# A change to a kernel

A Trainium2 kernel in raw Bass. Each change is traced through the code before it is run; then its result is given, and at the end why.

## The inputs

From the reference program:

~~~python
D_MODEL = 1024
BATCH = 1
SEQ = 1024
DEPTH = 1
DEC_BATCH = 1
DEC_SEQ = 64
PAST_LEN = 512
CHUNK = 64
Q_BLOCK = 128
H_FOX = 8
HD_FOX = 64
D_FOX = H_FOX * HD_FOX
D_CONV = 512
CONV_WIDTH = 31
CONV_STATE = CONV_WIDTH - 1
H_MEM = 4
HD_MEM = 128
D_MEM = H_MEM * HD_MEM
N_MEM = 256
N_BRANCH = 3
PEER_HEADS = 8
PEER_NKEYS = 128
PEER_N = PEER_NKEYS * PEER_NKEYS
PEER_DK = 256
PEER_TOPK = 16
PEER_TOK_BLOCK = 128
EPS = 1e-6
OFF_Q = 0
OFF_K = OFF_Q + D_FOX
OFF_V = OFF_K + D_FOX
OFF_F = OFF_V + D_FOX
OFF_GLU = OFF_F + H_FOX
OFF_MQ = OFF_GLU + 2 * D_CONV
OFF_G = OFF_MQ + D_MEM
IN_COLS = OFF_G + N_BRANCH * D_MODEL
kernel_name = 'fox_conformer_memory_peer_stream_step'
_drawn_inputs = setup_inputs
def setup_inputs(seed: int = 0) -> dict:
    key = jax.random.key(seed)
    ks = iter(jax.random.split(key, 40))
    def nrm(shape, scale):
        return jax.random.normal(next(ks), shape, jnp.float32) * scale
    def gain(shape):
        return 1.0 + nrm(shape, 0.05)
    L = DEPTH
    return {
        'x_prompt': nrm((BATCH, SEQ, D_MODEL), 1.0),
        'x_sample': nrm((DEC_BATCH, DEC_SEQ, D_MODEL), 1.0),
        'mem_prompt': nrm((BATCH, N_MEM, D_MODEL), 1.0),
        'cache_fox_k': nrm((L, DEC_BATCH, PAST_LEN, H_FOX, HD_FOX), 1.0),
        'cache_fox_v': nrm((L, DEC_BATCH, PAST_LEN, H_FOX, HD_FOX), 1.0),
        'cache_fox_logf': jax.nn.log_sigmoid(2.5 + nrm((L, DEC_BATCH, PAST_LEN, H_FOX), 0.5)),
        'cache_conv': nrm((L, DEC_BATCH, CONV_STATE, D_CONV), 0.5),
        'cache_mem_k': nrm((L, DEC_BATCH, N_MEM, H_MEM, HD_MEM), 1.0),
        'cache_mem_v': nrm((L, DEC_BATCH, N_MEM, H_MEM, HD_MEM), 1.0),
        'norm1_w': gain((L, D_MODEL)),
        'w_in': nrm((L, D_MODEL, IN_COLS), D_MODEL ** -0.5),
        'b_forget': 2.5 + nrm((L, H_FOX), 0.5),
        'fox_q_norm': gain((L, HD_FOX)),
        'fox_k_norm': gain((L, HD_FOX)),
        'w_fox_o': nrm((L, D_FOX, D_MODEL), D_FOX ** -0.5),
        'w_dw': nrm((L, CONV_WIDTH, D_CONV), CONV_WIDTH ** -0.5),
        'b_dw': nrm((L, D_CONV), 0.02),
        'conv_ln_w': gain((L, D_CONV)),
        'conv_ln_b': nrm((L, D_CONV), 0.02),
        'w_conv_o': nrm((L, D_CONV, D_MODEL), D_CONV ** -0.5),
        'mem_norm_w': gain((L, D_MODEL)),
        'w_mem_kv': nrm((L, D_MODEL, 2 * D_MEM), D_MODEL ** -0.5),
        'mem_q_norm': gain((L, HD_MEM)),
        'mem_k_norm': gain((L, HD_MEM)),
        'w_mem_o': nrm((L, D_MEM, D_MODEL), D_MEM ** -0.5),
        'w_out': nrm((L, D_MODEL, D_MODEL), D_MODEL ** -0.5),
        'norm2_w': gain((L, D_MODEL)),
        'peer_w_q': nrm((L, D_MODEL, PEER_HEADS * PEER_DK), D_MODEL ** -0.5),
        'peer_keys1': nrm((L, PEER_HEADS, PEER_NKEYS, PEER_DK // 2), (PEER_DK // 2) ** -0.5),
        'peer_keys2': nrm((L, PEER_HEADS, PEER_NKEYS, PEER_DK // 2), (PEER_DK // 2) ** -0.5),
        'peer_u': nrm((L, PEER_N, D_MODEL), D_MODEL ** -0.5),
        'peer_v': nrm((L, PEER_N, D_MODEL), 0.3),
    }
def setup_inputs(seed=0):
    import zlib
    import numpy as np
    out = dict(_drawn_inputs(seed))
    spreads = {}
    factors = {'cache_fox_logf': 21.532,
     'fox_q_norm': 4.113,
     'b_dw': 2.803,
     'conv_ln_b': 4.258,
     'mem_q_norm': 7.335}
    for name, (base, spread) in spreads.items():
        noise = np.random.default_rng([zlib.crc32(name.encode()), seed]).standard_normal(out[name].shape)
        drawn = base * np.exp(spread * noise) if base else spread * noise
        out[name] = __import__('jax').numpy.asarray(drawn.astype(out[name].dtype))
    for name, factor in factors.items():
        out[name] = (out[name] * factor).astype(out[name].dtype)
    return out
~~~

## The kernel

This version passes the check below. Parts that the changes do not touch are left out, as marked.

~~~python
from contextlib import ExitStack
import concourse.bass as bass
from concourse import mybir
F32 = mybir.dt.float32
F32R = mybir.dt.float32r
U32 = mybir.dt.uint32
ALU = mybir.AluOpType
ACT = mybir.ActivationFunctionType
AX = mybir.AxisListType.X
P = 128
D = 1024
KC = D // P
SEQ = 1024
NT = SEQ // P
SAM = 64
SAMPLE = NT
# ... lines 17 to 25 left out
NH, NK, TOPK = 8, 128, 16
# ... lines 27 to 93 left out
    def __init__(self, chunk, at, j=0):
        self.chunk, self.at, self.j = chunk, at, j
# ... lines 96 to 102 left out
        elif name in ("ga", "gb"):
# ... lines 104 to 110 left out
        before = groups[:i]
# ... lines 112 to 116 left out
def front(nc, io, scr, c, head_qT, head_kT):
# ... lines 118 to 124 left out
    with Phase(nc, "front") as p:
        xh, xl = (p.sb(f"x_T_{n}", [P, KC, SEQ + SAM], F32R) for n in ("upper", "lower"))
        wh, wl = ([p.sb(f"w_{n}{b}", [P, KC, BANK], F32R) for b in range(2)] for n in ("upper", "lower"))
        p.side = "right"
        raw = p.sb("w_raw", [P, KC, BANK])
        p.side = None
        fw, fh, fl = p.sb("f_w", [P, KC, HF]), p.sb("f_upper", [P, KC, HF], F32R), p.sb("f_lower", [P, KC, HF], F32R)
        y = p.sb("x_and_conv_y", [P, 2, CONV_OUT])
        x = [y[:, b, 0:D] for b in range(2)]
        with nc.sbuf_tensor("front_mem_T_upper", [P, KC, NMEM], F32R) as mh, nc.sbuf_tensor("front_mem_T_lower", [P, KC, NMEM], F32R) as ml:
# ... lines 135 to 165 left out
        s_raw, s_wh, s_wl = p.sems("w_in_sbuf", KC), p.sem("w_upper"), p.sem("w_lower")
# ... lines 167 to 199 left out
        with nc.Block() as block:
            @block.sync
            def _(sp):
# ... lines 203 to 205 left out
                def load_w(ci):
                    name = IN_CHUNKS[ci]
                    if ci:
                        sp.wait_ge(s_wl, S0 + KC * ci)
                    src = (io["w_mem_kv"][0, :, (name == "mv") * BANK:((name == "mv") + 1) * BANK] if name in ("mk", "mv")
                           else io["w_in"][0, :, column[name]:column[name] + BANK])
                    for k in range(KC):
# ... lines 213 to 232 left out
                def store(g):
                    if g.kind in ("copy", "gate"):
# ... lines 235 to 238 left out
                        elif g.chunk == "v":
                            dst = v_s if g.at == SAMPLE else v_p[g.at]
# ... lines 241 to 244 left out
                    elif g.chunk in ("k", "mk"):
                        sp.wait_ge(s_norm, S0 + g.norm + 1)
                        dst = mem_k[g.at] if g.chunk == "mk" else k_s if g.at == SAMPLE else k_p[g.at]
# ... lines 248 to 256 left out
                def store_norm_turned(g):
# ... lines 258 to 264 left out
                    else:
                        at = SEQ + PAST if g.at == SAMPLE else t0
# ... lines 267 to 284 left out
                def load_first():
# ... lines 286 to 289 left out
                    sp.wait_ge(s_wl, S0 + KC * len(IN_CHUNKS))
# ... lines 291 to 334 left out
            def _(pool):
# ... lines 336 to 342 left out
                for ci in range(len(IN_CHUNKS)):
# ... lines 344 to 346 left out
                    for k in range(KC):
                        pool.wait_ge(s_raw[k], S0 + 16 * (ci + 1))
                        pool.tensor_copy(wh[b][:, k, :], raw[:, k, :]).then_inc(s_wh, 1)
                        pool.wait_ge(s_wh, S0 + KC * ci + k + 1)
# ... lines 351 to 357 left out
            def _(pe):
# ... lines 359 to 361 left out
                def turn_x(xi):
# ... lines 363 to 366 left out
                    for k in range(KC):
# ... lines 368 to 379 left out
                def group(g):
# ... lines 381 to 387 left out
                    for k in range(KC):
                        if g.i == first[g.chunk] and g.kind != "f":
                            pe.wait_ge(s_wl, S0 + KC * ci + k + 1)
                        for m, (xpart, part) in enumerate((("upper", "upper"), ("upper", "lower"), ("lower", "upper"))):
                            xs = xh if xpart == "upper" else xl
                            if g.kind in ("ga", "gb", "f"):
# ... lines 394 to 397 left out
                                ins = pe.matmul(out, w, xs[:, k, t0:t0 + n], start=(k == 0 and m == 0), stop=(k == KC - 1 and m == 2))
                            else:
                                xi = NT + 1 + g.at if g.chunk in ("mk", "mv") else g.at
                                xs = turned_x(xi, xpart)
                                ins = pe.matmul(pC[0:g.rows, bank, :], xs[:, k, :], (wh if part == "upper" else wl)[b][:, k, :],
                                                start=(k == 0 and m == 0), stop=(k == KC - 1 and m == 2))
# ... lines 404 to 461 left out
            def _(act):
# ... lines 463 to 469 left out
                def upper(xi):
# ... lines 471 to 477 left out
                    for k in range(KC):
# ... lines 479 to 518 left out
                def keep_turned(ti, n):
                    act.wait_ge(s_turn, S0 + ti + 1)
                    if ti >= 2:
                        act.wait_ge(s_tout[ti % 2], S0 + 32 * (ti // 2))
                    act.activation(stage[:, ti % 2, :, 0:n], pT[:, turned_of(ti), :].rearrange("p (h t) -> p h t", t=P)[:, :, 0:n], ACT.Copy)\
                       .then_inc(s_turnk, 1)
# ... lines 525 to 530 left out
                for g in groups:
                    if g.i - TURN_LAG - 1 >= 0 and groups[g.i - TURN_LAG - 1].kind == "norm":
                        o = groups[g.i - TURN_LAG - 1]
                        keep_turned(turn_index[o.i], o.rows)
                    if 0 <= g.i - first["ga"] - 1 < CACHED:
                        keep_turned(MEMS + g.i - first["ga"] - 1, P)
# ... lines 537 to 539 left out
                for g in norm_groups[-TURN_LAG - 1:]:
                    keep_turned(turn_index[g.i], g.rows)
            @block.vector
            def _(dve):
# ... lines 544 to 552 left out
                def lower(xi):
# ... lines 554 to 556 left out
                    for k in range(KC):
# ... lines 558 to 681 left out
class Unit:
    def __init__(self, n):
# ... lines 684 to 689 left out
        sample = self.tile == SAMPLE
# ... lines 691 to 700 left out
        self.first, self.last = self.tile in (0, 4, SAMPLE), self.tile in (3, 7, SAMPLE)
# ... lines 702 to 705 left out
        self.at, self.cols = units[0].q_at, sum(v.rows for v in units)
# ... lines 707 to 711 left out
    step = -FOX_AHEAD
    for u in units:
        step = max(step, u.n - (FOX_AHEAD if u.fox else MEM_AHEAD))
        u.step, u.col_at = step, u.n % COLUMNS
        u.banks = [2 * (u.n % 2), 2 * (u.n % 2) + 1] if u.fox else [u.n % 4]
        u.slot, u.at = (u.n % PROBS, 0) if u.fox else (u.n // 2 % PROBS, u.n % 2 * BANK)
        before = units[:u.n]
# ... lines 719 to 728 left out
def blocks_at(n, spans):
    head, tile = n // (NT + 1), n % (NT + 1)
    now = []
    if 4 <= tile < SAMPLE and head < HF + HM:
        s = spans[3 * head]
        now.append((s, [b for b in range(len(s.blocks)) if b * 4 // len(s.blocks) == tile - 4]))
    for h, place in ((head, tile - SAMPLE), (head - 1, tile + 1)):
# ... lines 736 to 892 left out
                        if u.step + 1 == n:
                            scaled(u)
                    for u in units:
                        if u.step == n:
                            exps(u)
            @block.vector
            def _(dve):
                def maxes(u):
                    k = u.col_at
                    dve.wait_ge(s_scores, S0 + u.n + 1)
                    dve.wait_ge(s_exp, S0 + max(0, u.n - COLUMNS + 1))
                    if u.fox:
                        own = scores_of(u)[:, u.keys - u.rows:u.keys]
                        dve.tensor_tensor(own, own, c.causal[0:u.rows, 0:u.rows], ALU.add).then_inc(s_masked, 1)
                        dve.wait_ge(s_masked, S0 + u.n + 1)
                    dve.tensor_reduce(top[0:u.rows, k:k + 1], scores_of(u), AX, ALU.max, negate=True).then_inc(s_max, 1)
                def row_scale(u):
                    k = u.col_at
                    dve.wait_ge(s_exp, S0 + u.n + 1)
                    o = u.n - COLUMNS
                    if o >= FOX_UNITS:
                        dve.wait_ge(s_mscaled, S0 + o - FOX_UNITS + 1)
                    elif o >= 0:
                        dve.wait_ge(s_scaled, S0 + o + 1)
                    dve.reciprocal(inv[0:u.rows, k:k + 1], total[0:u.rows, k:k + 1]).then_inc(s_inv, 1)
                def out(s):
                    dve.wait_ge(s_sums, S0 + s.n + 1)
                    if s.fox:
                        mine = slice(s.b * DF, (s.b + 1) * DF)
                        dve.tensor_copy(foxT[mine, s.h // 2, s.at:s.at + s.cols], O[mine, s.n % 2, 0:s.cols]).then_inc(s_o, 1)
                    else:
                        dve.tensor_copy(memT[:, s.h, s.at:s.at + s.cols], O[:, s.n % 2, 0:s.cols]).then_inc(s_o, 1)
                for n in range(-FOX_AHEAD, END):
                    if 0 <= n < UNITS:
                        keep(dve, lambda dst, src: dve.tensor_copy(dst, src), units[n], 1)
                    for u in units:
                        if u.step + 1 == n:
                            row_scale(u)
                    for u in units:
                        if u.step == n:
                            maxes(u)
                    for s, some in blocks_at(n, spans):
                        if len(s.blocks) - 1 in some:
                            out(s)
U_RING, V_RING = 8, 8
GROUP = 4
# ... lines 939 to 945 stand in the diff
def tile_of(n):
    return min(n // (NH * TOPK), SAMPLE)
def head_of(n):
    if n < NH * TOPK * NT:
        return n // TOPK, n % TOPK
    n -= NH * TOPK * NT
    return NH * NT + n // (TOPK // 2), n % (TOPK // 2)
def head_end(H):
    return TOPK * (H + 1) if H < NH * NT else NH * TOPK * NT + TOPK // 2 * (H - NH * NT + 1)
def tile_end(t):
    return head_end(NH * (t + 1) - 1)
class Weights:
    def __init__(self, phase, name, source):
        self.source, self.pieces = source, source.shape[0] // P
        self.buf = phase.sb(name, [P, self.pieces, source.shape[1]])
        self.ready = phase.sem(f"{name}_in_sbuf")
    def load(self, sp):
        for k in range(self.pieces):
            sp.dma_start(self.buf[:, k, :], self.source[k * P:(k + 1) * P, :]).then_inc(self.ready, 16)
    def wait(self, eng):
        eng.wait_ge(self.ready, S0 + 16 * self.pieces)
class Late:
    def __init__(self, nc, io, p, first_head):
        self.p = p
        sb = p.sb
        self.h2, self.h2T, self.x2 = sb("h2", [P, D]), sb("h2_T", [P, KC, P]), [sb("x2_0", [P, D])]
        self.keysT = sb("keys_T", [P, 2 * NH, NK])
        self.stats, self.mv, self.std, self.rstd = sb("ln_stats", [P, 6]), sb("ln_mean_var", [P, 2]), sb("ln_std", [P, 1]), sb("ln_scale", [P, 1])
        self.ss, self.root, self.inv = sb("x2_sum", [P, 1]), sb("x2_root", [P, 1]), sb("x2_scale", [P, 1])
        self.idx, self.g = sb("expert_idx", [P, HEADS_AHEAD, TOPK], U32), sb("expert_gate", [P, HEADS_AHEAD, TOPK])
        self.twins = sb("twin_identity", [P, SAM])
        self.twin_idx, self.twin_g = sb("twin_idx", [P, HEADS_AHEAD, TOPK // 2], U32), sb("twin_gate", [P, HEADS_AHEAD, TOPK // 2])
        self.dots, self.gl, self.wt = (sb(n, [P, COLS]) for n in ("dots", "gelu", "weights"))
        self.qs, self.qT = sb("q", [P, 2 * NK]), sb("q_T", [P, 2, P])
        self.top, self.topi, self.topf = sb("side_top", [P, 2, TOPK]), sb("side_idx", [P, 2, TOPK], U32), sb("side_idx_f", [P, 2, TOPK])
        self.hot = sb("one_hot", [P, 2 * TOPK * TOPK])
        self.best, self.pos = sb("best", [P, TOPK]), sb("best_pos", [P, TOPK], U32)
        self.split, self.splitf = sb("pos_split", [P, 2, TOPK], U32), sb("pos_split_f", [P, 2, TOPK])
        self.pick, self.iota = sb("picked", [P, 2 * TOPK]), sb("iota", [P, TOPK])
        self.ebias, self.ex, self.esum, self.einv = sb("exp_bias", [P, 1]), sb("exps", [P, TOPK]), sb("exp_sum", [P, 1]), sb("exp_scale", [P, 1])
        with Lent(nc, None) as lent:
            self.foxT, self.memT = lent.sb("fox_T", [P, DC // P, SEQ + SAM]), lent.sb("mem_T", [P, HM, SEQ + SAM])
            lent.sem = p.sem
            self.w_branch = {n: Weights(lent, f"w_{n}_o", io[f"w_{n}_o"][0]) for n in ("fox", "mem", "conv")}
        self.u = [sb(f"u_rows{k}", [P, D]) for k in range(U_RING)]
        self.v = [sb(f"v_rows{k}", [P, D]) for k in range(V_RING)]
        self.x2.append(sb("x2_1", [P, D]))
        self.mT, self.gain = sb("merged_T", [P, KC, P]), sb("norm2_gain", [P, D])
# ... lines 994 to 998 left out
        half = NH // 2 * 2 * NK
        self.w_out = Weights(p, "w_out", io["w_out"][0])
        self.w_q = [Weights(p, "w_q_low", io["peer_w_q"][0][:, 0:half])]
        with Lent(nc, "right") as lent:
# ... lines 1003 to 1005 left out
            self.mT0, self.gain0 = lent.sb("merged_T_0", [P, KC, P]), lent.sb("norm2_gain_0", [P, D])
        self.w_q.append(Weights(p, "w_q_high", io["peer_w_q"][0][:, half:2 * half]))
def merge_and_experts(nc, io, scr, c, L, p):
# ... lines 1009 to 1012 left out
    cand, crest = hot[:, 0:TOPK * TOPK], hot[:, TOPK * TOPK:]
# ... lines 1014 to 1040 left out
    with nc.Block() as block:
        @block.sync
        def _(sp):
            def load_y(t):
                n, at = TILE_ROWS[t], SEQ + HIST if t == SAMPLE else t * P
                sp.wait_ge(s_yturn, S0 + max(0, t - 1))
                sp.dma_start(y[t % 2][:, :, 0:n], scr["y"].rearrange("j p t -> p j t")[:, :, at:at + n]).then_inc(s_yin[t % 2], 16)
            def load_gates(r):
                t, br = r // 3, r % 3
                if t <= SAMPLE:
# ... lines 1051 to 1053 left out
            def load_x(t):
                halves = [io["x_sample"][0]] * 2 if t == SAMPLE else [x_p[t, 0:SAM, :], x_p[t, SAM:P, :]]
# ... lines 1056 to 1058 left out
            for s, (name, dst) in enumerate((("peer_keys1", h2), ("peer_keys2", x2[0]))):
                sp.dma_start(dst[:].rearrange("p (h d) -> p h d", h=NH), io[name][0].rearrange("h k d -> k h d")).then_inc(s_keys, 16)
            load_gates(0)
            load_gates(1)
            load_y(1)
            L.w_out.load(sp)
            sp.dma_start(L.gain0[:], io["norm2_w"][0].partition_broadcast(P)).then_inc(s_gain, 16)
            L.w_q[0].load(sp)
            sp.wait_ge(s_kturn, S0 + NH)
            load_x(0)
            for t in range(NT + 1):
                n = TILE_ROWS[t]
                for br in range(3):
                    load_gates(3 * t + br + 2)
                if t + 2 <= SAMPLE:
                    load_y(t + 2)
                if t:
                    sp.wait_ge(s_merged, S0 + t + 1)
                    sp.dma_start(scr["m"][t, 0:n, :], m[t % 2][0:n, :]).then_inc(s_mout[t % 2], 16)
                if t == SAMPLE:
                    sp.dma_start(scr["m"][t, n:P, :], m[t % 2][0:n, :]).then_inc(s_mout[t % 2], 16)
            sp.wait_ge(s_mout[0], S0 + 16 * (NT // 2 + 1))
            sp.wait_ge(s_mout[1], S0 + 16 * (NT // 2))
            def load_merged(t):
                sp.wait_ge(s_hturn, S0 + t)
                sp.wait_ge(s_place, S0 + t)
                sp.dma_start(h2[:], scr["m"][t]).then_inc(s_m, 16)
            load_merged(1)
            L.w_q[1].load(sp)
            sp.dma_start(gain[:], io["norm2_w"][0].partition_broadcast(P)).then_inc(s_gain, 16)
            load_x(1)
            for t in range(1, NT):
                load_merged(t + 1)
                sp.wait_ge(s_y, S0 + t)
                sp.dma_start(y_p[t - 1], x2[(t - 1) % 2][:]).then_inc(s_yout, 16)
                sp.wait_ge(s_yout, S0 + 16 * t)
                load_x(t + 1)
            sp.wait_ge(s_y, S0 + NT)
            sp.dma_start(y_p[NT - 1], x2[(NT - 1) % 2][:]).then_inc(s_yout, 16)
            sp.wait_ge(s_y, S0 + NT + 1)
            sp.dma_start(io["y_sample"][0], x2[SAMPLE % 2][0:SAM, :]).then_inc(s_yout, 16)
            sp.wait_ge(s_yout, S0 + 16 * (NT + 1))
        @block.gpsimd
        def _(pool):
            pool.iota(iota[:], pattern=[[1, TOPK]], base=0, channel_multiplier=0,
                      allow_small_or_imprecise_dtypes=True).then_inc(s_iota, 1)
            pool.wait_ge(s_prod, S0 + HALVES)
# ... lines 1106 to 1112 stand in the diff
                        if H >= NH * NT:
                            pool.wait_ge(s_tidx, S0 + 2 * (H - NH * NT + 1))
                        else:
                            pool.wait_ge(s_done, S0 + H + 1)
                    if n >= U_RING:
# ... lines 1118 to 1129 stand in the diff
                if h == 0:
                    pe.wait_ge(s_keys, S0 + 32)
                if h >= 2:
                    pe.wait_ge(s_kkeep, S0 + h - 1)
                for s, src in enumerate((h2, x2[0])):
                    ins = pe.transpose(pH[:, h % 2, s * P:(s + 1) * P], src[:, h * P:(h + 1) * P], c.ident[:])
                ins.then_inc(s_kturn, 1)
            def turn_y(t):
                n = TILE_ROWS[t]
                pe.wait_ge(s_yin[t % 2], S0 + 16 * (t // 2 + 1))
                pe.wait_ge(s_yn, S0 + t)
                for j in range(CT):
                    ins = pe.transpose(pY[0:n, j * P:(j + 1) * P], y[t % 2][:, j, 0:n], c.ident[:])
                ins.then_inc(s_yturn, 1)
            def turn_yn(t):
                n = TILE_ROWS[t]
                pe.wait_ge(s_yn, S0 + t + 1)
                pe.wait_ge(s_silu, S0 + t)
                for k in range(BK):
                    ins = pe.transpose(pYT[:, k * P:k * P + n], yn[0:n, k * P:(k + 1) * P], c.ident[0:n, 0:n])
                ins.then_inc(s_ynT, 1)
            def product(t, br):
                n = TILE_ROWS[t]
                name = ("fox", "mem", "conv")[br]
                lhs = convT[:, :, 0:n] if br == 2 else (L.memT if br else L.foxT)[:, :, t * P:t * P + n]
                if br == 2:
                    pe.wait_ge(s_silu, S0 + t + 1)
                for h in range(2):
                    pe.wait_ge(s_used, S0 + max(0, 6 * t + 2 * br + h - 1))
                    for k in range(BK):
                        ins = pe.matmul(pP[0:n, h, :], lhs[:, k, :], L.w_branch[name].buf[:, k, h * BANK:(h + 1) * BANK],
                                        start=(k == 0), stop=(k == BK - 1))
                    ins.then_inc(s_prod, 1)
            def turn_merged(t):
                if t:
                    pe.wait_ge(s_m, S0 + 16 * t)
                else:
                    pe.wait_ge(s_merged, S0 + 1)
                    pe.wait_ge(s_kkeep, S0 + NH)
                pe.wait_ge(s_hT, S0 + t)
                src = h2 if t else m[0]
                for k in range(KC):
                    ins = pe.transpose(pH[:, k // 4, (k % 4) * P:(k % 4 + 1) * P], src[:, k * P:(k + 1) * P], c.ident[:])
                ins.then_inc(s_mturn, 1)
            def project_out(t, i):
                if i == 0:
                    if t == 0:
                        L.w_out.wait(pe)
                    pe.wait_ge(s_mT, S0 + t + 1)
                h, k = i // KC, i % KC
                ins = pe.matmul(pH[:, h, :], (mT if t else L.mT0)[:, k, :], L.w_out.buf[:, k, h * BANK:(h + 1) * BANK], start=(k == 0), stop=(k == KC - 1))
                if i == 2 * KC - 1:
                    ins.then_inc(s_outp, 1)
            def turn_h2(t):
                pe.wait_ge(s_h2, S0 + t + 1)
                for k in range(KC):
                    ins = pe.transpose(pH[:, k // 4, (k % 4) * P:(k % 4 + 1) * P], h2[:, k * P:(k + 1) * P], c.ident[:])
                ins.then_inc(s_hturn, 1)
            def query(R):
                wq = L.w_q[R % NH // 4]
                if R in (0, 4):
                    wq.wait(pe)
                pe.wait_ge(s_hT, S0 + R // NH + 1)
                pe.wait_ge(s_qtk, S0 + R)
                pe.wait_ge(s_qk, S0 + R)
                for k in range(KC):
                    ins = pe.matmul(pQ[:, 0, 0:2 * NK], h2T[:, k, :], wq.buf[:, k, R % 4 * 2 * NK:(R % 4 + 1) * 2 * NK],
                                    start=(k == 0), stop=(k == KC - 1))
                ins.then_inc(s_q, 1)
            def turn_query(R):
                pe.wait_ge(s_qk, S0 + R + 1)
                pe.wait_ge(s_qtk, S0 + R)
                for s in range(2):
                    ins = pe.transpose(pQ[:, 0, (2 + s) * P:(3 + s) * P], qs[:, s * NK:(s + 1) * NK], c.ident[:])
                ins.then_inc(s_qt, 1)
            def score(R):
                pe.wait_ge(s_qtk, S0 + R + 1)
                if R:
                    pe.wait_ge(s_route, S0 + ROUTE * (R - 1) + SCORES_READ)
                for s in range(2):
                    ins = pe.matmul(pS[:, 0, s * NK:(s + 1) * NK], qT[:, s, :], keysT[:, 2 * (R % NH) + s, :], start=True, stop=True)
                ins.then_inc(s_sc, 1)
            turn_y(0)
            for w in L.w_branch.values():
                w.wait(pe)
            for t in range(NT + 1):
                for br in range(3):
                    product(t, br)
                    if br == 0:
                        turn_yn(t)
                    if br == 2 and t < SAMPLE:
                        turn_y(t + 1)
                    if (t, br) == (1, 0):
                        turn_merged(0)
                    elif (t, br) == (1, 1):
                        for i in range(KC):
                            project_out(0, i)
                    elif (t, br) == (1, 2):
                        for i in range(KC, 2 * KC):
                            project_out(0, i)
                    elif (t, br) == (2, 0):
                        turn_h2(0)
                    elif (t, br) == (2, 1):
                        query(0)
                    elif (t, br) == (2, 2):
                        turn_query(0)
                    elif (t, br) == (3, 0):
                        score(0)
                        query(1)
                    elif (t, br) == (3, 1):
                        turn_query(1)
                    elif (t, br) == (4, 1):
                        score(1)
                        query(2)
                    elif (t, br) == (4, 2):
                        turn_query(2)
                    elif (t, br) == (7, 1):
                        score(2)
            query(3)
            turn_query(3)
# ... lines 1250 to 1268 stand in the diff
                if t and at == 0:
                    pe.wait_ge(s_tile, S0 + t)
                rows = SAM if t == SAMPLE else P
                pe.wait_ge(s_diag, S0 + n + 1)
                pe.wait_ge(s_v[n % V_RING], 16 * (n // V_RING + 1))
                for h in range(2):
                    ins = pe.matmul(acc[0:rows, h, :], diag[n % DIAGS][:, 0:rows], v[n % V_RING][:, h * BANK:(h + 1) * BANK],
                                    start=(at == 0), stop=(n == tile_end(t) - 1), skip_group_check=True)
                ins.then_inc(s_sum, 1)
        @block.scalar
        def _(act):
            for h in range(NH):
                act.wait_ge(s_kturn, S0 + h + 1)
                act.activation(keysT[:, 2 * h:2 * h + 2, :], pH[:, h % 2, 0:2 * P].rearrange("p (s k) -> p s k", s=2), ACT.Copy)\
                   .then_inc(s_kkeep, 1)
            act.wait_ge(s_twins, S0 + 1)
            def root_y(t):
                n = TILE_ROWS[t]
                act.wait_ge(s_ln, S0 + 2 * t + 2)
                act.wait_ge(s_rstd, S0 + t)
                act.activation(std[0:n, :], mv[0:n, 1:2], ACT.Sqrt, bias=c.eps[0:n, 0:1]).then_inc(s_std, 1)
            def silu(t):
                n = TILE_ROWS[t]
                act.wait_ge(s_ynT, S0 + t + 1)
                act.wait_ge(s_prod, S0 + 6 * t)
                for k in range(BK):
                    ins = act.activation(convT[:, k, 0:n], pYT[:, k * P:k * P + n], ACT.Silu,
                                         scale=c.vec[:, V_LNW + k:V_LNW + k + 1], bias=c.vec[:, V_LNB + k:V_LNB + k + 1])
                ins.then_inc(s_silu, 1)
            def keep_merged(t):
                act.wait_ge(s_mturn, S0 + t + 1)
                act.activation((mT if t else L.mT0)[:], pH[:].rearrange("p a (k t) -> p (a k) t", t=P), ACT.Copy).then_inc(s_mT, 1)
            def square(t):
                act.wait_ge(s_x2, S0 + t + 1)
                act.wait_ge(s_inv, S0 + t)
                act.activation(h2[:], x2[t % 2][:], ACT.Square, accum_out=ss[:]).then_inc(s_sq, 1)
                act.wait_ge(s_sq, S0 + t + 1)
                act.activation(root[:], ss[:], ACT.Sqrt, scale=1.0 / D, bias=c.eps[:, 0:1]).then_inc(s_root, 1)
            def keep_h2(t):
                act.wait_ge(s_hturn, S0 + t + 1)
                act.wait_ge(s_q, S0 + NH * t)
                act.activation(h2T[:], pH[:].rearrange("p a (k t) -> p (a k) t", t=P), ACT.Copy).then_inc(s_hT, 1)
            def keep_query(R):
                act.wait_ge(s_q, S0 + R + 1)
                act.wait_ge(s_qt, S0 + R)
                act.activation(qs[:], pQ[:, 0, 0:2 * NK], ACT.Copy).then_inc(s_qk, 1)
            def keep_turned(R):
                act.wait_ge(s_qt, S0 + R + 1)
                act.wait_ge(s_sc, S0 + R)
                act.activation(qT[:], pQ[:, 0, 2 * P:4 * P].rearrange("p (s t) -> p s t", s=2), ACT.Copy).then_inc(s_qtk, 1)
# ... lines 1319 to 1322 left out
            def diagonals(G):
                act.wait_ge(s_wt, S0 + G + 1)
                for n in range(GROUP * G, GROUP * (G + 1)):
                    if n >= DIAGS:
                        act.wait_ge(s_sum, S0 + n - DIAGS + 1)
                    rows = SAM if tile_of(n) == SAMPLE else P
                    act.activation(diag[n % DIAGS][:, 0:rows], twins[:] if rows == SAM else c.ident[:], ACT.Copy,
                                   scale=wt[:, n % COLS:n % COLS + 1]).then_inc(s_diag, 1)
            def gelu(G):
                cols = slice(GROUP * G % COLS, GROUP * G % COLS + GROUP)
                act.wait_ge(s_dot, S0 + GROUP * (G + 1))
                act.activation(gl[:, cols], dots[:, cols], ACT.Gelu).then_inc(s_gelu, 1)
            def keep_sum(t):
                act.wait_ge(s_sum, S0 + tile_end(t))
                act.wait_ge(s_y, S0 + t)
                act.activation(tile_sum[:], acc[:].rearrange("p a n -> p (a n)"), ACT.Copy).then_inc(s_tile, 1)
            root_y(0)
            for t in range(NT + 1):
                silu(t)
                if t == 1:
                    keep_merged(0)
                elif t == 2:
                    keep_h2(0)
                    keep_query(0)
                elif t == 3:
                    keep_query(1)
                    keep_turned(1)
                elif t == 4:
                    keep_query(2)
                if t < SAMPLE:
                    root_y(t + 1)
                if t == 1:
                    square(0)
                elif t == 2:
                    keep_turned(0)
                elif t == 4:
                    keep_turned(2)
                    exps(0)
                elif t == 7:
                    exps(1)
            keep_query(3)
            for G in range(STEPS // GROUP):
                n = GROUP * G
                t, (H, j) = tile_of(n), head_of(n)
                h = H - NH * t
                if t and n == tile_end(t - 1) + 2 * GROUP:
                    keep_sum(t - 1)
                if G:
                    diagonals(G - 1)
                gelu(G)
                if t < SAMPLE:
                    if j == 4:
# ... lines 1375 to 1393 stand in the diff
        @block.vector
        def _(dve):
            dve.wait_ge(s_iota, S0 + 1)
            dve.tensor_tensor(twins[:], c.ident[:, 0:SAM], c.ident[:, SAM:P], ALU.add).then_inc(s_twins, 1)
            s = Chain(dve, s_route)
            sides = [pS[:, 0, i * NK:(i + 1) * NK] for i in range(2)]
            pairs = lambda ap: ap.rearrange("p (m a) -> p m a", a=TOPK)
            def route(R, piece):
                a = R % HEADS_AHEAD
                if piece == 0:
                    dve.wait_ge(s_sc, S0 + R + 1)
                    for i in range(2):
                        s.step(dve.max(top[:, i, 0:8], sides[i]))
                elif piece in (1, 2):
                    i = piece - 1
                    s.wait()
                    s.step(dve.match_replace(rep[:, i, :], top[:, i, 0:8], sides[i], LOWEST))
                    s.step(dve.max_index(topi[:, i, 0:8], top[:, i, 0:8], sides[i]))
                elif piece == 3:
                    s.wait()
                    for i in range(2):
                        s.step(dve.max(top[:, i, 8:16], rep[:, i, :]))
                elif piece == 4:
                    s.wait()
                    for i in range(2):
                        s.step(dve.max_index(topi[:, i, 8:16], top[:, i, 8:16], rep[:, i, :]))
                elif piece == 5:
                    s.wait()
                    s.step(dve.tensor_copy(topf[:], topi[:]))
                    s.step(dve.tensor_tensor(pairs(cand), top[:, 0, :].unsqueeze(2).broadcast_to([P, TOPK, TOPK]),
                                             top[:, 1, :].unsqueeze(1).broadcast_to([P, TOPK, TOPK]), ALU.add))
                elif piece == 6:
                    s.wait()
                    dve.wait_ge(s_ex, S0 + R)
                    s.step(dve.max(best[:, 0:8], cand))
                elif piece == 7:
                    s.wait()
                    s.step(dve.match_replace(crest, best[:, 0:8], cand, LOWEST))
                    s.step(dve.max_index(pos[:, 0:8], best[:, 0:8], cand))
                elif piece == 8:
                    s.wait()
                    s.step(dve.max(best[:, 8:16], crest))
                    s.wait()
                    dve.tensor_scalar(ebias[:], best[:, 0:1], -1.0, None, ALU.mult).then_inc(s_eb, 1)
                elif piece == 9:
                    s.wait()
                    s.step(dve.max_index(pos[:, 8:16], best[:, 8:16], crest))
                elif piece == 10:
                    s.wait()
                    s.step(dve.tensor_scalar(split[:, 0, :], pos[:], 4, None, ALU.logical_shift_right))
                    s.step(dve.tensor_scalar(split[:, 1, :], pos[:], TOPK - 1, None, ALU.bitwise_and))
# ... lines 1445 to 1447 left out
                elif piece == 12:
                    s.wait()
                    s.step(dve.tensor_tensor(pairs(hot[:]), splitf[:].rearrange("p s j -> p (s j)").unsqueeze(2).broadcast_to([P, 2 * TOPK, TOPK]),
                                             iota[:].unsqueeze(1).broadcast_to([P, 2 * TOPK, TOPK]), ALU.is_equal))
                elif piece == 13:
                    s.wait()
                    hot4 = hot[:].rearrange("p (s j a) -> p s j a", s=2, a=TOPK)
                    s.step(dve.tensor_tensor(hot4, hot4, topf[:].unsqueeze(2).broadcast_to([P, 2, TOPK, TOPK]), ALU.mult))
# ... lines 1456 to 1458 left out
                elif piece == 15:
# ... lines 1460 to 1462 left out
                    dve.scalar_tensor_tensor(idx[:, a, :], pick[:, 0:TOPK], float(NK), pick[:, TOPK:], ALU.mult, ALU.add).then_inc(s_done, 1)
                    assert s.taken == ROUTE * (R + 1), s.taken
                    if R >= NH * NT:
                        dve.wait_ge(s_done, S0 + R + 1)
                        halves(twin_idx[:, a, :], idx[:, a, :], s_tidx)
            def halves(dst, src, done):
                half = TOPK // 2
                dve.tensor_copy(dst[0:SAM], src[0:SAM, 0:half]).then_inc(done, 1)
                dve.tensor_copy(dst[SAM:P], src[SAM:P, half:]).then_inc(done, 1)
            def gate(R):
# ... lines 1473 to 1477 left out
                if R >= NH * NT:
# ... lines 1479 to 1500 left out
            def total(t):
                rows = SAM if t == SAMPLE else P
                if t == SAMPLE:
# ... lines 1504 to 1506 left out
                rows_sum = acc[0:rows, :, :].rearrange("p a n -> p (a n)") if t == SAMPLE else tile_sum[:]
# ... lines 1508 to 1512 left out
            def weights(G):
                H, j = head_of(GROUP * G)
                cols = slice(GROUP * G % COLS, GROUP * G % COLS + GROUP)
                if j == 0:
                    if H >= NH * NT:
                        dve.wait_ge(s_tg, S0 + 2 * (H - NH * NT + 1))
                    else:
                        dve.wait_ge(s_gate, S0 + H + 1)
                gates = (twin_g if H >= NH * NT else g)[:, H % HEADS_AHEAD, j:j + GROUP]
# ... lines 1522 to 1535 left out
            sums = Chain(dve, s_msum)
            def gated(t, br):
                n, r = TILE_ROWS[t], 3 * t + br
                if br == 0 and t >= 2:
                    if t == 2:
                        dve.wait_ge(s_mturn, S0 + 1)
                    else:
                        dve.wait_ge(s_mout[t % 2], S0 + 16 * (t // 2 - (t % 2 == 0)))
                dve.wait_ge(s_gin[r % 2], S0 + 16 * (r // 2 + 1))
                for h in range(2):
                    cols = slice(h * BANK, (h + 1) * BANK)
                    gate_of, dst = gates[r % 2][0:n, cols], m[t % 2][0:n, cols]
                    dve.wait_ge(s_prod, S0 + 2 * r + h + 1)
                    dve.tensor_tensor(gate_of if br else dst, pP[0:n, h, :], gate_of, ALU.mult).then_inc(s_used, 1)
                    dve.wait_ge(s_used, S0 + 2 * r + h + 1)
                    if br:
                        sums.link(dve.tensor_tensor(dst, dst, gate_of, ALU.add))
                    behind(2 * r + h)
                dve.sem_inc(s_gused[r % 2], 1)
                if br == 2:
                    dve.sem_inc(s_merged, 1)
            def behind(e):
                if 20 <= e < 36:
                    route(0, e - 20)
                elif 36 <= e < 52:
                    if e == 36:
                        gate(0)
                    route(1, e - 36)
            norm_y(0)
            for t in range(NT + 1):
                for br in range(3):
                    gated(t, br)
                if t < SAMPLE:
                    norm_y(t + 1)
                if t == 1:
                    residual(0)
                    normed(0)
            for n in range(STEPS):
                t, (H, j) = tile_of(n), head_of(n)
                h = H - NH * t
                if n == (tile_end(t - 1) if t else 0):
                    place(t)
                dot(n)
                if n % GROUP == 1 and n > GROUP:
                    weights(n // GROUP - 1)
                if t < SAMPLE:
# ... lines 1582 to 1588 stand in the diff
                else:
                    if H + 2 < HEADS:
                        route(H + 2, 2 * j)
                        route(H + 2, 2 * j + 1)
                    if j == 4 and H + 1 < HEADS:
                        gate(H + 1)
                if t and n == tile_end(t - 1) + 14:
                    total(t - 1)
            weights(STEPS // GROUP - 1)
            total(SAMPLE)
OUTS = (("y_prompt", (1, SEQ, D)), ("y_sample", (1, SAM, D)),
        ("fox_k_prompt", (1, 1, SEQ, HF, DF)), ("fox_v_prompt", (1, 1, SEQ, HF, DF)), ("fox_logf_prompt", (1, 1, SEQ, HF)),
        ("conv_prompt", (1, 1, HIST, DC)),
        ("mem_k_prompt", (1, 1, NMEM, HM, DM)), ("mem_v_prompt", (1, 1, NMEM, HM, DM)),
        ("fox_k_sample", (1, 1, SAM, HF, DF)), ("fox_v_sample", (1, 1, SAM, HF, DF)), ("fox_logf_sample", (1, 1, SAM, HF)),
        ("conv_sample", (1, 1, HIST, DC)))
class Constants:
    pass
def build(nc, io):
    scr = {name: nc.dram_tensor(f"scr_{name}", shape, F32).ap() for name, shape in (
        ("qT", (HF, DF + 2, TOK)), ("kT", (HF, DF + 2, PAST + TOK)),
        ("mqT", (HM, DM, TOK)), ("mkT", (2, HM, DM, NMEM)), ("gates", (NT + 1, P, GATES)),
        ("y", (CT, P, CONV_OUT)), ("m", (NT + 1, P, D)))}
    with ExitStack() as stack:
        c = Constants()
        c.ident = stack.enter_context(nc.sbuf_tensor("identity", [P, P], F32))
        c.vec = stack.enter_context(nc.sbuf_tensor("feature_vectors", [P, V_ROWS], F32))
        c.causal = stack.enter_context(nc.sbuf_tensor("causal_mask", [P, P], F32))
        c.eps = stack.enter_context(nc.sbuf_tensor("eps", [P, 1], F32))
        with Lent(nc, "right") as lent:
            first_head = lent.sb("first_q_T", [P, SEQ + SAM]), lent.sb("first_k_T", [P, SEQ + PAST + SAM])
        front(nc, io, scr, c, *first_head)
        with Phase(nc, "late") as p:
            late = Late(nc, io, p, first_head)
            attention(nc, io, scr, c, late)
            merge_and_experts(nc, io, scr, c, late, p)
INS = ("x_prompt", "x_sample", "mem_prompt", "cache_fox_k", "cache_fox_v", "cache_fox_logf", "cache_conv",
       "cache_mem_k", "cache_mem_v", "norm1_w", "w_in", "b_forget", "fox_q_norm", "fox_k_norm", "w_fox_o",
       "w_dw", "b_dw", "conv_ln_w", "conv_ln_b", "w_conv_o", "mem_norm_w", "w_mem_kv", "mem_q_norm", "mem_k_norm",
       "w_mem_o", "w_out", "norm2_w", "peer_w_q", "peer_keys1", "peer_keys2", "peer_u", "peer_v")
def kernel(**inputs):
    import numpy as _np
    import concourse.bacc as _bacc
    from concourse import mybir as _mybir
    from concourse.bass_utils import run_bass_kernel_spmd as _run
    nc = _bacc.Bacc("TRN2", target_bir_lowering=False, num_devices=1)
# ... lines 1635 to 1644 left out
~~~

## The check

Each version is built for the chip and then run in the instruction-level simulator with its race detector on. The run must end, and the outputs must be finite and agree with the reference within bounds. A version can fail by a data race, a semaphore race, a deadlock, NaN or inf, wrong values, a read of memory that it has not written, or a refusal by the build. The simulator fills memory that was never written with NaN and refuses most reads of bytes that still belong to an earlier tile.

## Change 1, to the kernel above

~~~diff
--- before.py
+++ after.py
@@ -939,7 +939,7 @@
 COLS = 32
 DIAGS = 8
 HEADS_AHEAD = 4
-V_LAG = 12
+V_LAG, V_LAG_LAST = 12, 5
 STEPS = NH * TOPK * NT + NH * TOPK // 2
 HEADS = NH * (NT + 1)
 ROUTE, SCORES_READ = 23, 6
@@ -1106,7 +1106,8 @@
             def rows_of(n):
                 H, j = head_of(n)
                 return (twin_idx if H >= NH * NT else idx)[:, H % HEADS_AHEAD, j:j + 1]
-            for n in range(STEPS + V_LAG):
+            m = 0
+            for n in range(STEPS + V_LAG_LAST):
                 if n < STEPS:
                     H, j = head_of(n)
                     if j == 0:
@@ -1118,12 +1119,13 @@
                         pool.wait_ge(s_dot, S0 + n - U_RING + 1)
                     pool.indirect_dma_start(u[n % U_RING][:], None, io["peer_u"][0],
                                             bass.IndirectOffsetOnAxis(ap=rows_of(n), axis=0)).then_inc(s_u[n % U_RING], 16)
-                m = n - V_LAG
-                if m >= 0:
+                lag = max(V_LAG_LAST, min(V_LAG, (STEPS - n) // 4 + V_LAG_LAST))
+                while m <= n - lag:
                     if m >= V_RING:
                         pool.wait_ge(s_sum, S0 + m - V_RING + 1)
                     pool.indirect_dma_start(v[m % V_RING][:], None, io["peer_v"][0],
                                             bass.IndirectOffsetOnAxis(ap=rows_of(m), axis=0)).then_inc(s_v[m % V_RING], 16)
+                    m += 1
         @block.tensor
         def _(pe):
             for h in range(NH):
@@ -1250,19 +1252,41 @@
             for n in range(STEPS):
                 t, (H, j) = tile_of(n), head_of(n)
                 at = n - (tile_end(t - 1) if t else 0)
-                step = j if t < SAMPLE else 2 * j
-                if H + 3 < HEADS and step == 2:
-                    score(H + 3)
-                elif H + 4 < HEADS and step == (6 if H else 10):
-                    query(H + 4)
-                elif H + 4 < HEADS and step == (12 if H else 15):
-                    turn_query(H + 4)
+                if t == SAMPLE:
+                    if j == 0 and H + 4 < HEADS:
+                        score(H + 4)
+                    elif j == 3 and H + 5 < HEADS:
+                        turn_query(H + 5)
+                    elif j == 7 and H + 6 < HEADS:
+                        query(H + 6)
+                elif H == NH * NT - 1:
+                    if j == 3:
+                        turn_query(H + 4)
+                    elif j == 7:
+                        query(H + 5)
+                    elif j == 8:
+                        score(H + 4)
+                    elif j == 11:
+                        turn_query(H + 5)
+                    elif j == 15:
+                        query(H + 6)
+                else:
+                    if H == 0 and j == 2:
+                        score(3)
+                    elif j == (2 if H else 6):
+                        query(H + 4)
+                    elif j == (8 if H else 11):
+                        turn_query(H + 4)
+                    elif j == 14:
+                        score(H + 4)
+                    elif j == 15 and H == NH * NT - 2:
+                        query(H + 5)
                 if t < SAMPLE:
                     if at == 2:
                         turn_merged(t + 1)
-                    elif 8 <= at < 8 + 6 * KC and at % 3 == 2:
-                        project_out(t + 1, (at - 8) // 3)
-                    elif at == 4 * TOPK + 1:
+                    elif 5 <= at < 5 + 6 * KC and at % 3 == 2:
+                        project_out(t + 1, (at - 5) // 3)
+                    elif at == 4 * TOPK - 4:
                         turn_h2(t + 1)
                 if n == 0:
                     pe.wait_ge(s_used, S0 + HALVES)
@@ -1375,19 +1399,25 @@
                         keep_turned(H + 3)
                     elif j == 12:
                         exps(H + 2)
+                    if H == NH * NT - 1:
+                        if j == 8:
+                            keep_query(H + 4)
+                        elif j == 12:
+                            keep_turned(H + 4)
+                    elif j == 12:
                         keep_query(H + 4)
-                    if (h, j) == (0, 8):
+                    if (h, j) == (0, 12):
                         keep_merged(t + 1)
                     elif (h, j) == (4, 0):
                         square(t + 1)
                     elif (h, j) == (4, 8):
                         keep_h2(t + 1)
                 else:
-                    if j == 0 and h and H + 3 < HEADS:
-                        keep_query(H + 3)
+                    if j == 0 and H + 4 < HEADS:
+                        keep_query(H + 4)
                     elif j == 4:
-                        if H + 3 < HEADS:
-                            keep_turned(H + 3)
+                        if H + 4 < HEADS:
+                            keep_turned(H + 4)
                         if H + 2 < HEADS:
                             exps(H + 2)
             diagonals(STEPS // GROUP - 1)
@@ -1582,7 +1612,7 @@
                     route(H + 2, j)
                     if j == 8:
                         gate(H + 1)
-                    if (h, j) == (3, 14):
+                    if (h, j) == (4, 0):
                         residual(t + 1)
                     elif (h, j) == (4, 6):
                         normed(t + 1)
~~~

### Trace

1. Hunks, in the diff's order.
 - (a) `V_LAG, V_LAG_LAST = 12, 5`: constants only.
 - (b), (c) Pool loop: trip count `STEPS + V_LAG_LAST`. `m` becomes a running counter and `lag` shrinks near the end. Touches `v[m % V_RING]`, `s_sum`, `s_v`, and reads of `idx`/`twin_idx`.
 - (d) PE loop: new placing of `score`, `query`, `turn_query` (banks `pQ`, `pS`; semaphores `s_q`, `s_qt`, `s_sc`). `project_out` starts at `at` 5 and `turn_h2` moves to `at` 60 (bank pair `pH`).
 - (e) ACT loop: `keep_query` and `keep_turned` replaced for H = 63 and the sample heads; `keep_merged` moves from (0, 8) to (0, 12).
 - (f) DVE loop: `residual(t + 1)` moves from (3, 14) to (4, 0).

2. Numbers. NH = 8, TOPK = 16, NT = 8, so STEPS = 8·16·8 + 64 = 1088, HEADS = 72, NH·NT = 64. The sample tile starts at n = 1024 with 8 steps a head. GROUP = 4, so ACT group G covers n = 4G to 4G+3, and j is 0, 4, 8 or 12 on its trips.

3. Pool lag. At n = 0, `(1088 - 0) // 4 + 5` is clipped to 12; the value drops below 12 only where (1088 − n)//4 < 7, from n = 1061. At n = 1060 it is 12 and m reaches 1048. At n = 1061 it is 6 + 5 = 11, so m = 1049 and 1050 are both issued. At n = 1088 it is 5 and m runs to 1083; at n = 1092, m runs to 1087. All 1088 rows are gathered once, in order. Each gather beyond the first eight is still behind `pool.wait_ge(s_sum, S0 + m - V_RING + 1)`. At n = 1061, m = 1050 needs 1043 sums, and the u gather of 1061 needs s_dot 1054. PE can make those sums from diagonals of steps already dotted, provided PE is otherwise free. No fault is visible here.

4. PE, before the loop: `query(3)` and `turn_query(3)`. Scores 0, 1 and 2 are done. So `s_q` stands at S0+4 once query(3) ends, and query(4) is the fifth increment.

5. PE, first trips with H = 0, t = 0, at = n. At n = 2: `if H == 0 and j == 2: score(3)`, then `turn_merged(1)`. score(3) waits `s_qtk` ≥ S0+4, which is `keep_turned(3)` at ACT j = 4, G = 1. That trip needs diagonals(0) (no sum wait, n < DIAGS) and gelu(1), which needs 8 dots. DVE can make those without PE sums: of PE's work, route(2, j) needs only score(2), issued before the loop. So n = 2 proceeds. turn_merged(1) waits `s_m` ≥ S0+16, `load_merged(1)` on the sync queue, and `s_hT` ≥ S0+1, keep_h2(0), issued earlier.

6. PE at n = 3 and n = 4 has no extra work (3 < 5; 4 % 3 = 1). At n = 5: `elif 5 <= at < 5 + 6 * KC and at % 3 == 2`, and 5 % 3 = 2, so `project_out(1, 0)` is issued before the sum of step 5. Inside, i = 0 gives `pe.wait_ge(s_mT, S0 + t + 1)` with t = 1: s_mT ≥ S0+2. Who gives the second increment?

7. `s_mT` is raised only in `keep_merged`. keep_merged(0) ran in the earlier ACT loop at t = 1. keep_merged(1) now stands at `if (h, j) == (0, 12)`, that is G = 3, n = 12. In that ACT trip the issue order is: diagonals(2), gelu(3), then `elif j == 12: exps(H + 2)`, then, as H = 0 is not 63, `elif j == 12: keep_query(H + 4)`, then keep_merged(1).

8. Can ACT pass keep_query(4)? It begins `act.wait_ge(s_q, S0 + R + 1)` with R = 4: s_q ≥ S0+5. By step 4 that is query(4). Its only issue is `elif j == (2 if H else 6): query(H + 4)`; for H = 0 that is j = 6, n = 6. PE is held at n = 5. So PE at n = 5 needs keep_merged(1), which is behind keep_query(4) on ACT, which needs query(4), which is behind project_out(1, 0) on PE.

9. Could either queue step round the other? The Trainium skill's page on PSUM says ScalarE, VectorE and GpSimdE queues are strict FIFO; its TensorE page lets only LDWEIGHTS be pulled ahead, with matmuls in program order. query(4) is a matmul behind an explicit wait in PE's stream, so it does not overtake. The cycle stands on every schedule.

10. Check against the old order, whose constants differ. Old keep_merged(1) was at (0, 8), G = 2, ahead of keep_query(4) at j = 12, and project_out began at n = 8. PE's wait at n = 8 was met by ACT's G = 2 with no query needed. Only moving keep_merged behind keep_query(H + 4), while head 0 keeps its late query, closes the loop. For tile 1 and later, h = 0 has H ≥ 8, query(H + 4) is at j = 2, ahead of at = 5, and the diagonals there need s_sum ≥ n0+4 with n0+5 done: that case would run.

11. turn_h2 at `at` 60 waits for `normed` at DVE (4, 6), at = 70. DVE gets there: residual at 64 needs project_out i = 15, issued at `at` 50; ACT square at (4, 0) sits behind diagonals to step 63, needing 56 sums with 60 done. Pool's v row at n = 70 is 58, needing 51. This closes.

12. Sample crossing. PE at n = 1024 first issues score(68), waiting for keep_turned(68) (ACT n = 1028) and six steps of route(67) (DVE n = 1032 and 1033). ACT's diagonals to 1027 need 1020 sums, and 1024 exist; weights(257) at DVE 1033 needs gelu(257), which needs 1032 dots. It goes through. At H = 63, query(68) at n = 1015 needs keep_turned(67) at ACT n = 1020, behind diagonals to 1019 needing 1012 sums; also met. The body of `place` is left out, and nothing above rests on it.

13. Weighing. The cycle at PE step 5 of tile 0 is certain and is met before any tail change takes effect. No race or unwritten read shows in the printed lines before it: the new project_out still sits behind s_mT, and keep_merged behind s_mturn. The forecast is that PE, ACT and then the engines waiting on them stop for ever in the first head of the expert loop.

Verdict before the run: it deadlocks (chance of passing: 3 in 100).

### Result

The version deadlocked.

~~~text
DeadlockException: Deadlock detected!
simulate(): machine quiescent with 14 timeline(s) still parked — deadlock:
  Core 0: ACT waits for PE, PE waits for ACT.
  Core 0: ACT is stuck at I-25021 (EventSemaphore, just before kernel.py:1338): late_q (Sem168) is 5 and must be >= 6. PE I-18956 (Matmult, kernel.py:1198) would add 1, but comes 13 instructions after I-18940, where PE is stuck; 67 more instructions would add to it.
  Core 0: PE is stuck at I-18940 (Matmult, kernel.py:1182): late_mergedT_kept (Sem159) is 2 and must be >= 3. ACT I-25024 (Activation, kernel.py:1324) would add 1, but comes 2 instructions after I-25021, where ACT is stuck; 7 more instructions would add to it.
  Core 0: DVE is stuck at I-29314 (TensorTensor, kernel.py:1553): late_gelu (Sem148) is 5 and must be >= 6. ACT I-25035 (Activation, kernel.py:1358) would add 1, but comes 9 instructions aft
~~~

## Trying a fix

Step 8 of the trace found this cycle. `late_q` 5 against 6 is ACT in `keep_query(4)`, waiting for `query(4)`; `late_mergedT_kept` 2 against 3 is PE in `project_out(1, 0)`, waiting for `keep_merged(1)`. DVE's `late_gelu` line, cut off, only follows from ACT's stop.

~~~diff
--- before.py
+++ after.py
@@ -1400,4 +1400,6 @@
                     elif j == 12:
                         exps(H + 2)
+                    if (h, j) == (0, 12):
+                        keep_merged(t + 1)
                     if H == NH * NT - 1:
                         if j == 8:
@@ -1407,7 +1409,5 @@
                     elif j == 12:
                         keep_query(H + 4)
-                    if (h, j) == (0, 12):
-                        keep_merged(t + 1)
-                    elif (h, j) == (4, 0):
+                    if (h, j) == (4, 0):
                         square(t + 1)
                     elif (h, j) == (4, 8):
~~~

`keep_merged(1)` now precedes `keep_query(4)`. With PE held at step 5, `diagonals(2)` needs 4 sums and 5 exist; `gelu(3)` needs 16 dots, which need no further sum. PE then reaches `query(4)` at step 6. No buffer or count changes. The risk is a hidden fault at the scores now issued at j = 14 or at the sample crossing, though those waits also close on recount. The left-out bodies of `place` and `exps` stay likely harmless. Chance of passing: 88 in 100.

The patched version passed the check.

The run confirms that `keep_merged` ahead of `keep_query(H + 4)` breaks the cycle and that no second fault lay behind it in the simulator; the patched version was not run on a chip. The patch cures the fault: it adds no wait and keeps every placing of the change, except that `keep_query(H + 4)` now follows `keep_merged` at (0, 12) in tiles 0 to 7. The forecast's "likely harmless" was a guess at left-out lines. No other printed place shows the slip.

## Why change 1 failed

The rule is that each engine meets its waits in stream order. It comes from the code and from the Trainium skill's pages on PSUM and TensorE: ScalarE is strictly FIFO and TensorE's matmuls stay in program order. Before the change `keep_merged` stood at (0, 8), ahead of `keep_query(4)`, so PE's `project_out(1, 0)` needed no query that was still to come. A chip would hang likewise (not run).

The trace in hindsight. The forecast of a deadlock was right. Steps 6 to 8 decided it.

Step 10 is false in "Only moving keep_merged behind keep_query(H + 4), while head 0 keeps its late query, closes the loop". Head 0's query was not kept: it moved from step 10 to j = 6. With the query at 6 and `project_out` still starting at 8, `query(4)` would precede it on PE and the loop would not close. The new start at 5 is needed too. With the old 10 for the query and 8 for `project_out`, the move of `keep_merged` alone would be enough.

Steps 3, 11 and 12 cover places the failing run never reached; the pass of the patched version, which leaves those lines as they were, supports them in the simulator. The left-out body of `place` decided nothing, but step 12 is false in "nothing above rests on it": DVE must pass `place(8)` at n = 1024 to reach 1033, and the `load_merged(1)` of step 5 waits on `s_place`.

To carry over. When work is moved on in-order engines that wait on each other, write each stream's issue order for every case, a special-cased first head included, and check that no chain of waits leads back to an increment standing behind the wait it began with.
